# Two-layer decoder forward pass: conv mixer, FFNs, windowed attention with sinks

A Trainium2 kernel in Tile, and a series of changes to it. Each change is traced through the code, then its result is given.

The kernel carries 512 prompt columns and 8 sample columns (`T` = 520) through two layers, with features on partitions and the residual in `h[0]` to `h[7]`. Weight blocks arrive by `nc.sync.dma_start` in `raw`, are split by the scalar and vector engines into a high and a low F32R part, and `dense` or `products` runs three products per block into PSUM tiles of tags A, B and C, two banks each. `Norm` sums squares as each `h[m]` is finished; its `finish` turns the sums into a reciprocal root and broadcasts it by matmul through banks `"b"` and `"o"`. Attention works on 128 queries and one key head at a time, with the sample columns handled between the two pairs of key heads. Every tag of `acts` and `const` has one slot, which a tile takes at its first write once every access to the slot's earlier tile is done.

## The inputs

The reference program's inputs, by name, type and shape:

~~~text
x_prompt: float32 [1, 512, 1024]
x_sample: float32 [8, 1, 1024]
state_conv: float32 [1, 8, 2, 1024]
cache_k_win: float32 [8, 128, 4, 64]
cache_v_win: float32 [8, 128, 4, 64]
p_prompt: float32 [2, 1, 512, 256]
p_sample: float32 [2, 8, 1, 256]
norm_mix_g: float32 [2, 1024]
norm_ffn_g: float32 [2, 1024]
norm_ple_g: float32 [2, 1024]
kv_norm_g: float32 [1024]
final_norm_g: float32 [1024]
conv_w_in: float32 [1, 1024, 3072]
conv_w: float32 [1, 3, 1024]
conv_w_out: float32 [1, 1024, 1024]
w_k: float32 [1024, 256]
w_v: float32 [1024, 256]
w_q: float32 [1, 1024, 1024]
sinks: float32 [1, 16]
w_o: float32 [1, 1024, 1024]
ffn_w_gate: float32 [2, 1024, 2816]
ffn_w_up: float32 [2, 1024, 2816]
ffn_w_down: float32 [2, 2816, 1024]
ple_w_proj: float32 [2, 256, 1024]
ple_w_gate: float32 [2, 1024, 1024]
~~~

## The kernel

This version passes the check below.

~~~python
from contextlib import ExitStack
import numpy as np
import concourse.bacc as bacc
import concourse.bass as bass
import concourse.tile as tile
from concourse import mybir
from concourse.bass_utils import run_bass_kernel_spmd
F32 = mybir.dt.float32
F32R = mybir.dt.float32r
I32 = mybir.dt.int32
AF = mybir.ActivationFunctionType
ALU = mybir.AluOpType
AX = mybir.AxisListType
D = 1024
S = 512
NB = 8
T = S + NB
TH = T // 2
KD = D // 128
FF = 2816
MF = FF // 128
PLE = 256
KP = PLE // 128
HD = 64
NH = 16
NKV = 4
GR = NH // NKV
WIN = 128
PAST = 2048
ROT = 16
THETA = 500000.0
EPS = 1e-6
NEG = -1e30
N_MIX0, N_FFN0, N_PLE0, N_KV, N_MIX1, N_FFN1, N_PLE1, N_FIN = range(8)
def _program(nc, a, o):
    with tile.TileContext(nc) as tc, ExitStack() as ctx:
        cp = ctx.enter_context(tc.tile_pool(name="const", bufs=1))
        ap = ctx.enter_context(tc.tile_pool(name="acts", bufs=1))
        tp = ctx.enter_context(tc.tile_pool(name="temps", bufs=6))
        sp = ctx.enter_context(tc.tile_pool(name="small", bufs=4))
        wr = ctx.enter_context(tc.tile_pool(name="wraw", bufs=3))
        wp = ctx.enter_context(tc.tile_pool(name="wpair", bufs=4))
        pp = ctx.enter_context(tc.tile_pool(name="ps2", bufs=1, space=bass.MemoryType.PSUM))
        pq = ctx.enter_context(tc.tile_pool(name="ps1", bufs=1, space=bass.MemoryType.PSUM))
        V, A, G, TE = nc.vector, nc.scalar, nc.gpsimd, nc.tensor
        def const(name, shape):
            t = cp.tile(shape, F32, tag=name, name=name)
            G.dma_start(t, a[name])
            return t
        def temp(name, dt=F32, shape=None):
            return tp.tile(shape or [128, T], dt, tag="t", name=name)
        banks = {"tags": "ABC", "i": 0}
        def ps2(name):
            tags = banks["tags"]
            banks["i"] += 1
            return pp.tile([128, 2, 512], F32, tag=tags[banks["i"] % len(tags)], name=name)
        def ps1(name, shape=None):
            return pq.tile(shape or [128, 512], F32, tag="b", bufs=1, name=name)
        def halves(t):
            return t.rearrange("p (a c) -> p a c", a=2)
        gains = const("gains", [128, 8, KD])
        h = [cp.tile([128, T], F32, tag=f"h{k}", name=f"h{k}") for k in range(KD)]
        nc.sync.dma_start(h[0], a["xT"][:, 0, :])
        ones = cp.tile([128, 1], F32, tag="ones", name="ones")
        G.memset(ones, 1.0 / D)
        g8 = cp.tile([128, KD], F32, tag="g8", name="g8")
        V.tensor_scalar(g8, gains[:, N_MIX1, :], HD ** -0.5, None, ALU.mult)
        def gain(n, k):
            return g8[:, k:k + 1] if n == N_MIX1 else gains[:, n, k:k + 1]
        def slot(tag, shape, dt, name):
            return ap.tile(shape, dt, tag=tag, name=name)
        def xpair(i, name):
            t = slot(f"X{i}", [128, 2, T], F32R, name)
            return t[:, 0, :], t[:, 1, :]
        DTAGS = ["E2", "E3", "E4", "E5", "E0", "E1"] + [f"D{i}" for i in range(3, 11)]
        def dpairs(n, first, name):
            out, i = [], first
            while len(out) < n:
                tag = DTAGS[i]
                i += 1
                w = 1 if tag[0] == "E" else 2
                t = slot(tag, [128, w, 2, T], F32R, f"{name}{tag}")
                out += [(t[:, q, 0, :], t[:, q, 1, :]) for q in range(w)]
            return out[:n]
        def split_to(pair, src):
            A.copy(pair[0], src)
            V.tensor_tensor(pair[1], src, pair[0].bitcast(F32), ALU.subtract)
        def prep(pair, n, k):
            A.mul(pair[0], h[k], gain(n, k))
            V.scalar_tensor_tensor(pair[1], h[k], gain(n, k), pair[0].bitcast(F32), ALU.mult, ALU.subtract)
        def wsplit(w, name, step=8, dst=None):
            kt = w.shape[1]
            res = []
            for k0 in range(0, kt, step):
                n = min(step, kt - k0)
                raw = wr.tile([128, 8, 128], F32, tag="raw", name=f"{name}r{k0}")
                nc.sync.dma_start(raw[:, :n], w[:, k0:k0 + n, :])
                for q0 in range(0, n, 4):
                    q = min(4, n - q0)
                    if dst is None:
                        pr = wp.tile([128, 2, 4, 128], F32R, tag="pair", name=f"{name}p{k0 + q0}")
                    else:
                        pr = dst[:, :, k0 + q0:k0 + q0 + q]
                    A.copy(pr[:, 0, :q], raw[:, q0:q0 + q])
                    V.tensor_tensor(pr[:, 1, :q], raw[:, q0:q0 + q], pr[:, 0, :q].bitcast(F32), ALU.subtract)
                    res += [(pr[:, 0, i, :], pr[:, 1, i, :]) for i in range(q)]
            return res
        def dense(w, xs, name, mid=None, ws=None):
            ps = ps2(name)
            ws = ws or wsplit(w, name)
            n = len(ws)
            for k in range(n):
                if mid and k == 5:
                    mid()
                (wh, wl), (xh, xl) = ws[k], xs[k]
                for i, (l, r) in enumerate(((wh, xh), (wh, xl), (wl, xh))):
                    for c in range(2):
                        TE.matmul(ps[:, c, :TH], l, r[:, c * TH:(c + 1) * TH],
                                  start=(k == 0 and i == 0), stop=(k == n - 1 and i == 2))
            return ps[:, :, :TH]
        def products(ps, ws, xs, cols, mid=None):
            n = len(ws)
            for k in range(n):
                if mid and k == 5:
                    mid()
                (wh, wl), (xh, xl) = ws[k], xs[k]
                for i, (l, r) in enumerate(((wh, xh), (wh, xl), (wl, xh))):
                    TE.matmul(ps, l, r[:, cols], start=(k == 0 and i == 0), stop=(k == n - 1 and i == 2))
        class Norm:
            def __init__(self, name, cols=slice(0, T), tag="r"):
                self.name, self.cols, self.tag, self.n = name, cols, tag, 0
                self.w = cols.stop - cols.start
                self.acc = cp.tile([128, T], F32, tag="r2" if cols.start else "acc", name=f"acc{name}")
            def add(self, k):
                x, acc = h[k][:, self.cols], self.acc[:, :self.w]
                if self.n == 0:
                    A.activation(acc, x, AF.Square)
                else:
                    sq = temp(f"sq{self.name}{k}")[:, :self.w]
                    A.activation(sq, x, AF.Square)
                    V.tensor_tensor(acc, acc, sq, ALU.add)
                self.n += 1
            def finish(self):
                nm_, w = self.name, self.w
                q = 104 if w == T else 52
                nq = w // q
                ms = ps1(f"ms{nm_}", [128, 16])
                for c in range(nq):
                    TE.matmul(ms[:q, c:c + 1], self.acc[:, c * q:(c + 1) * q], ones, start=True, stop=True)
                x, yi, y, e = (sp.tile([128, 8], d, tag=f"n{i}", bufs=1, name=f"n{i}{nm_}")[:q, :nq]
                               for i, d in enumerate((F32, I32, F32, F32)))
                V.tensor_scalar(x, ms[:q, :nq], EPS, None, ALU.add)
                V.tensor_scalar(yi, x.bitcast(I32), 1, None, ALU.logical_shift_right)
                V.tensor_scalar(y.bitcast(I32), yi, -1.0, 1597463007.0, ALU.mult, ALU.add)
                for _ in range(3):
                    V.scalar_tensor_tensor(e, y, -0.5, y, ALU.mult, ALU.mult)
                    V.tensor_tensor(e, e, x, ALU.mult)
                    V.scalar_tensor_tensor(y, e, 1.5, y, ALU.add, ALU.mult)
                yr = sp.tile([128, 2, 8], F32R, tag="nr", bufs=1, name=f"nr{nm_}")
                V.tensor_copy(yr[:q, 0, :nq], y)
                V.tensor_tensor(yr[:q, 1, :nq], y, yr[:q, 0, :nq].bitcast(F32), ALU.subtract)
                r = self.r = cp.tile([128, T], F32, tag=self.tag, name=f"r{nm_}")
                n0 = min(nq, 4)
                for lo, hi, tag in ((0, n0, "o"), (n0, nq, "b")):
                    if lo == hi:
                        continue
                    ps = pq.tile([128, 512], F32, tag=tag, name=f"rb{nm_}{lo}")
                    for c in range(lo, hi):
                        for i in range(2):
                            TE.matmul(ps[:, (c - lo) * q:(c - lo + 1) * q],
                                      yr[:q, i, c:c + 1].broadcast_to([q, 128]), identr[:q, :q],
                                      start=(i == 0), stop=(i == 1))
                    A.copy(r[:, lo * q:hi * q], ps[:, :(hi - lo) * q])
        def resid(m, ps, norm, nid, pair):
            V.tensor_tensor(halves(h[m]), halves(h[m]), ps, ALU.add)
            after(m, norm, nid, pair)
        def after(m, norm, nids, pairs):
            norm.add(m)
            for nid, pr in zip(nids, pairs):
                prep(pr[m], nid, m)
        cx = [xpair(k, f"cx{k}") for k in range(KD)]
        nm = Norm("c")
        prep(cx[0], N_MIX0, 0)
        w00 = wsplit(a["w_in"][0], "w00", 4)
        for k in range(1, KD):
            nc.sync.dma_start(h[k], a["xT"][:, k, :])
        for k in range(1, KD):
            prep(cx[k], N_MIX0, k)
        ident = const("ident", [128, 128])
        identr = cp.tile([128, 128], F32R, tag="identr", name="identr")
        A.copy(identr, ident)
        convw = const("convw", [128, 3, KD])
        cstate = const("cstate", [128, KD, 2, NB])
        tabc = const("tabc", [128, T])
        tabs = const("tabs", [128, T])
        mask = const("mask", [128, 2 * WIN])
        sinkb = const("sinkb", [128, NH])
        sinkr = const("sinkr", [128, 1])
        for k in range(KD):
            nm.add(k)
        cs = cp.tile([128, KD, 2 + 2 * NB], F32, tag="cs", name="cs")
        G.tensor_copy(cs[:, :, 2 + NB:], cstate[:, :, 1, :])
        yx = dpairs(KD, 0, "y")
        for j in range(KD):
            pc = dense(a["w_in"][3 * j], cx, f"pc{j}", ws=w00 if j == 0 else None)
            px_ = dense(a["w_in"][3 * j + 1], cx, f"px{j}", nm.finish if j == 0 else None)
            if j == 0:
                r = nm.r
                r2 = cp.tile([128, T], F32, tag="r2", name="r2")
                V.tensor_tensor(r2, r, r, ALU.mult)
            u = temp(f"u{j}")
            V.tensor_tensor(halves(u), px_, halves(r2), ALU.mult)
            V.tensor_tensor(halves(u), pc, halves(u), ALU.mult)
            w = [convw[:, q, j:j + 1] for q in range(3)]
            c = temp(f"c{j}")
            A.mul(c, u, w[2])
            V.scalar_tensor_tensor(c[:, 1:S], u[:, 0:S - 1], w[1], c[:, 1:S], ALU.mult, ALU.add)
            V.scalar_tensor_tensor(c[:, 2:S], u[:, 0:S - 2], w[0], c[:, 2:S], ALU.mult, ALU.add)
            V.scalar_tensor_tensor(c[:, S:], cstate[:, j, 1, :], w[1], c[:, S:], ALU.mult, ALU.add)
            V.scalar_tensor_tensor(c[:, S:], cstate[:, j, 0, :], w[0], c[:, S:], ALU.mult, ALU.add)
            G.tensor_copy(cs[:, j, :2 + NB], u[:, S - 2:])
            V.tensor_tensor(c, c, r, ALU.mult)
            pb = dense(a["w_in"][3 * j + 2], cx, f"pb{j}")
            V.tensor_tensor(halves(c), pb, halves(c), ALU.mult)
            split_to(yx[j], c)
        nc.sync.dma_start(o["cs"], cs)
        def ffn(i, fx, nf):
            dp = slot("DP", [128, KP, 2, T], F32R, f"p{i}")
            pe = [(dp[:, q, 0, :], dp[:, q, 1, :]) for q in range(KP)]
            hid = dpairs(MF, 0, f"hid{i}")
            for m in range(MF):
                pg = dense(a["w_gate"][i, m], fx, f"g{i}{m}", nf.finish if m == 0 else None)
                t = temp(f"tg{i}{m}")
                V.tensor_tensor(halves(t), pg, halves(nf.r), ALU.mult)
                A.activation(t, t, AF.Silu)
                pu = dense(a["w_up"][i, m], fx, f"u{i}{m}")
                u = temp(f"tu{i}{m}")
                V.tensor_tensor(halves(u), pu, halves(nf.r), ALU.mult)
                V.tensor_tensor(u, t, u, ALU.mult)
                split_to(hid[m], u)
            for q in range(KP):
                pt = temp(f"pt{i}{q}")
                nc.sync.dma_start(pt, a["pT"][i, :, q, :])
                split_to(pe[q], pt)
            px = [xpair(k, f"px{i}{k}") for k in range(KD)]
            nq = Norm(f"q{i}")
            for m in range(KD):
                pd = dense(a["w_down"][i, m], hid, f"d{i}{m}")
                resid(m, pd, nq, ((N_PLE0, N_PLE1)[i],), (px,))
            return px, pe, nq
        fx = [xpair(k, f"fx0{k}") for k in range(KD)]
        nf = Norm("f0")
        for m in range(KD):
            po = dense(a["w_out"][m], yx, f"po{m}")
            resid(m, po, nf, (N_FFN0,), (fx,))
        px, pe, nq = ffn(0, fx, nf)
        kx, mx = dpairs(KD, 0, "kx"), dpairs(KD, 7, "mx")
        nk = Norm("k")
        for m in range(KD):
            pg = dense(a["w_pgate"][0, m], px, f"pg0{m}", nq.finish if m == 0 else None)
            t = temp(f"tq0{m}")
            V.tensor_tensor(halves(t), pg, halves(nq.r), ALU.mult)
            A.activation(t, t, AF.Sigmoid)
            pj = dense(a["w_proj"][0, m], pe, f"pj0{m}")
            V.tensor_tensor(halves(t), pj, halves(t), ALU.mult)
            V.tensor_tensor(h[m], h[m], t, ALU.add)
            after(m, nk, (N_KV, N_MIX1), (kx, mx))
        dp = slot("DP", [128, 2, T], F32, "rope")
        cr, sr = dp[:, 0, :], dp[:, 1, :]
        shuf = list(range(8, 16)) + list(range(0, 8)) + list(range(16, 32))
        ksm = cp.tile([128, 2, NB], F32, tag="ksm", name="ksm")
        vsm = cp.tile([128, 2, NB], F32, tag="vsm", name="vsm")
        qsm = cp.tile([128, 8, NB], F32, tag="qsm", name="qsm")
        def rope(ps, name, t=None):
            q = temp(f"{name}a")
            V.stream_shuffle(halves(q), ps, shuf)
            V.tensor_tensor(q, q, sr, ALU.mult)
            t = temp(f"{name}b") if t is None else t
            V.tensor_tensor(halves(t), ps, halves(cr), ALU.mult)
            V.tensor_tensor(t, t, q, ALU.add)
            return t
        def dup(dst, src, e):
            nc.sync.dma_start(dst[(1 - e) * HD:(2 - e) * HD].bitcast(F32), src[e * HD:(e + 1) * HD].bitcast(F32))
        def ksplit(p, tag, t):
            kt = slot(tag, [128, 2, 2, T], F32R, f"kk{p}")
            for e in range(2):
                rows = slice(e * HD, (e + 1) * HD)
                A.copy(kt[rows, e, 0], t[rows])
                V.tensor_tensor(kt[rows, e, 1], t[rows], kt[rows, e, 0].bitcast(F32), ALU.subtract)
                dup(kt[:, e], kt[:, e], e)
            return kt
        kt32 = []
        for p in range(2):
            pk = dense(a["w_k"][p], kx, f"k{p}", nk.finish if p == 0 else None)
            if p == 0:
                r = nk.r
                V.tensor_tensor(cr, tabc, r, ALU.mult)
                V.tensor_tensor(sr, tabs, r, ALU.mult)
            t = rope(pk, f"k{p}", cp.tile([128, T], F32, tag="k32", name="k32") if p else None)
            nc.sync.dma_start(o["kw"][:, p, :], t[:, S - WIN:])
            G.tensor_copy(ksm[:, p, :], t[:, S:])
            kt32.append(t)
        vt = []
        for p in range(2):
            pv = dense(a["w_v"][p], kx, f"v{p}")
            t = cp.tile([128, T], F32, tag="r2", name="vt1") if p else temp("vt0")
            V.tensor_tensor(halves(t), pv, halves(r), ALU.mult)
            nc.sync.dma_start(o["vw"][:, p, :], t[:, S - WIN:])
            G.tensor_copy(vsm[:, p, :], t[:, S:])
            vt.append(t)
        def vsplit(p, tag):
            vv = slot(tag, [128, 2, 4, 3, HD], F32R, f"vv{p}")
            G.memset(vv[:, :, :, 1, :].bitcast(F32), 0.0)
            ps = ps1(f"vps{p}", [128, 4, 2, HD])
            for n in range(4):
                TE.transpose(ps[:, n].rearrange("p e d -> p (e d)"), vt[p][:, n * 128:(n + 1) * 128], ident)
            A.copy(vv[:, 0, :, 0::2, :], ps)
            V.tensor_tensor(vv[:, 1, :, 0::2, :], ps, vv[:, 0, :, 0::2, :].bitcast(F32), ALU.subtract)
            return vv.rearrange("p x n e d -> p x n (e d)")
        vv0 = vsplit(0, "D9")
        kk0 = ksplit(0, "D8", kt32[0])
        qx = [None] * 8
        def qtile(t_):
            qx[t_] = q2 = slot(f"X{t_}", [128, 2, T], F32R, f"q{t_}")
            t = rope(dense(a["w_q"][t_], mx, f"q{t_}"), f"q{t_}")
            G.tensor_copy(qsm[:, t_, :], t[:, S:])
            lo = temp(f"qlo{t_}", F32R)
            for e in range(2):
                rows = slice(e * HD, (e + 1) * HD)
                A.copy(q2[rows, e], t[rows])
                V.tensor_tensor(lo[rows], t[rows], q2[rows, e].bitcast(F32), ALU.subtract)
                dup(q2[:, e], lo, e)
        def unit(p, n, e, kt, vv, po):
            nk_ = 1 if n == 0 else 2
            kc = slice(max(n - 1, 0) * 128, (n + 1) * 128)
            w = nk_ * 128
            nm_ = f"{p}{n}{e}"
            ps = pp.tile([128, 4, 256], F32, tag="C", name=f"s{nm_}")
            for j in range(4):
                for i in range(2):
                    TE.matmul(ps[:, j, :w], qx[4 * p + j][:, e, n * 128:(n + 1) * 128], kt[:, e, i, kc],
                              start=(i == 0), stop=(i == 1))
            P = slot(f"E{e}", [128, 4, 256], F32, f"P{nm_}")
            mxs = sp.tile([128, 4], F32, tag="mxs", name=f"mxs{nm_}")
            for j in range(4):
                V.tensor_tensor_reduce(P[:, j, :w], ps[:, j, :w], mask[:, 256 - w:], 1.0, -3e38,
                                       ALU.add, ALU.max, mxs[:, j:j + 1])
            sk = sinkb[:, 8 * p + 4 * e:8 * p + 4 * e + 4]
            V.tensor_tensor(mxs, mxs, sk, ALU.max)
            nmx = sp.tile([128, 4], F32, tag="nmx", name=f"nmx{nm_}")
            V.tensor_scalar(nmx, mxs, -1.0, None, ALU.mult)
            es = sp.tile([128, 4], F32, tag="es", name=f"es{nm_}")
            V.tensor_tensor(es, sk, mxs, ALU.subtract)
            A.activation(es, es, AF.Exp)
            sm = sp.tile([128, 4], F32, tag="sm", name=f"sm{nm_}")
            for j in range(4):
                A.activation(P[:, j, :w], P[:, j, :w], AF.Exp, bias=nmx[:, j:j + 1], accum_out=sm[:, j:j + 1])
            V.tensor_tensor(sm, sm, es, ALU.add)
            V.reciprocal(sm, sm)
            for j in range(4):
                V.tensor_scalar(P[:, j, :w], P[:, j, :w], sm[:, j:j + 1], None, ALU.mult)
            PT = [slot(f"E{2 + 2 * e + i}", [128, 2, 512], F32R, f"PT{nm_}{i}") for i in range(2)]
            for c in range(nk_):
                pt = ps1(f"pt{nm_}{c}")
                for j in range(4):
                    TE.transpose(pt[:, j * 128:(j + 1) * 128], P[:, j, c * 128:(c + 1) * 128], ident)
                A.copy(PT[0][:, c], pt)
                V.tensor_tensor(PT[1][:, c], pt, PT[0][:, c].bitcast(F32), ALU.subtract)
            for c in range(nk_):
                b = n - nk_ + 1 + c
                for i, (x, y) in enumerate(((0, 0), (0, 1), (1, 0))):
                    TE.matmul(po, vv[:, x, b, e * HD:e * HD + 128], PT[y][:, c],
                              start=(e == 0 and c == 0 and i == 0), stop=(e == 1 and c == nk_ - 1 and i == 2))
        def attn(p, kt, vv, oh, ol):
            for n in range(4):
                po = pq.tile([128, 512], F32, tag="o", bufs=1, name=f"av{p}{n}")
                for e in range(2):
                    unit(p, n, e, kt, vv, po)
                po = po.rearrange("p (j c) -> p j c", j=4)
                c = slice(n * 128, (n + 1) * 128)
                A.copy(oh[:, :, c], po)
                V.tensor_tensor(ol[:, :, c], po, oh[:, :, c].bitcast(F32), ALU.subtract)
        def otiles(p, th, tl):
            return slot(th, [128, 4, T], F32R, f"oh{p}"), slot(tl, [128, 4, T], F32R, f"ol{p}")
        for t_ in range(4):
            qtile(t_)
        banks["tags"] = "AB"
        o0 = otiles(0, "D3", "D10")
        attn(0, kk0, vv0, *o0)
        for t_ in range(4, 8):
            qtile(t_)
        kk1 = ksplit(1, "D4", kt32[1])
        vv1 = vsplit(1, "D5")
        ks = slot("D6", [128, 2, NB, WIN + 2], F32, "ks")
        for p in range(2):
            nc.sync.dma_start(ks[:, p, :, :WIN], a["kc"][:, p, :, :])
            G.tensor_copy(ks[:, p, :, WIN], ksm[:, p, :])
        vc = slot("D7", [128, NB, 256], F32, "vc")
        nc.sync.dma_start(vc, a["vc"])
        nc.sync.dma_start(o["kc"], ks[:, :, :, 1:WIN + 1])
        nc.sync.dma_start(o["vc"], vc[1:])
        o1 = otiles(1, "D8", "D9")
        psx = ps1("psx")
        for p in range(2):
            qe = slot(f"X{p}", [128, NB * 128], F32, f"qe{p}")
            G.memset(qe, 0.0)
            for j in range(4):
                for e in range(2):
                    rows = slice(e * HD, (e + 1) * HD)
                    c0 = 8 * p + 4 * e + j
                    G.tensor_copy(qe[rows, c0:c0 + 7 * 144 + 1:144], qsm[rows, 4 * p + j, :])
            for b in range(NB):
                TE.matmul(psx[:, :WIN + 1], qe[:, b * 128:(b + 1) * 128], ks[:, p, b, :WIN + 1],
                          start=(p == 0 and b == 0), stop=(p == 1 and b == NB - 1))
        mxs = sp.tile([128, 1], F32, tag="smx", name="smx")
        V.tensor_reduce(mxs, psx[:, :WIN + 1], AX.X, ALU.max)
        V.tensor_tensor(mxs, mxs, sinkr, ALU.max)
        nmx = sp.tile([128, 1], F32, tag="snm", name="snm")
        V.tensor_scalar(nmx, mxs, -1.0, None, ALU.mult)
        es = sp.tile([128, 1], F32, tag="ses", name="ses")
        A.activation(es, sinkr, AF.Exp, bias=nmx)
        sm = sp.tile([128, 1], F32, tag="ssm", name="ssm")
        P = slot("X2", [128, T], F32, "sP")
        A.activation(P[:, :WIN + 1], psx[:, :WIN + 1], AF.Exp, bias=nmx, accum_out=sm)
        V.tensor_tensor(sm, sm, es, ALU.add)
        V.reciprocal(sm, sm)
        V.tensor_scalar(P[:, :WIN + 1], P[:, :WIN + 1], sm, None, ALU.mult)
        pst = ps1("pst")
        TE.transpose(pst[:, :128], P[:, :128], ident)
        TE.matmul(pst[:, 128:256], P[:, WIN:WIN + 1].broadcast_to([128, 128]), ident, start=True, stop=True)
        pts = slot("X3", [128, 2, T], F32, "sPT")[:, 0, :]
        V.tensor_copy(pts[:, :256], pst[:, :256])
        pso = ps1("pso", [128, 2, NB, 8])
        sov = cp.tile([128, 2, NB, 8], F32, tag="so", name="so")
        for p in range(2):
            for b in range(NB):
                TE.matmul(pso[:, p, b, :], vc[:, b, p * 128:(p + 1) * 128],
                          pts[:, b * 16 + 8 * p:b * 16 + 8 * p + 8], start=True, stop=True)
            nw = pts[:, 128:256].rearrange("p (b c) -> p b c", b=NB)[:, :, 8 * p:8 * p + 8]
            V.tensor_tensor(sov[:, p], nw, vsm[:, p, :].unsqueeze(2).broadcast_to([128, NB, 8]), ALU.mult)
        V.tensor_tensor(sov, sov, pso, ALU.add)
        for p, (oh, ol) in enumerate((o0, o1)):
            for e in range(2):
                rows = slice(e * HD, (e + 1) * HD)
                src = sov[rows, p, :, 4 * e:4 * e + 4].rearrange("p b j -> p j b")
                A.copy(oh[rows, :, S:], src)
                V.tensor_tensor(ol[rows, :, S:], src, oh[rows, :, S:].bitcast(F32), ALU.subtract)
        attn(1, kk1, vv1, *o1)
        for m in range(KD):
            po = dense(a["w_o"][m, :, 0:4], [(o0[0][:, j], o0[1][:, j]) for j in range(4)], f"o0{m}")
            V.tensor_tensor(halves(h[m]), halves(h[m]), po, ALU.add)
        fx = [xpair(k, f"fx1{k}") for k in range(KD)]
        nf = Norm("f1")
        for m in range(KD):
            po = dense(a["w_o"][m, :, 4:8], [(o1[0][:, j], o1[1][:, j]) for j in range(4)], f"o1{m}")
            resid(m, po, nf, (N_FFN1,), (fx,))
        banks["tags"] = "ABC"
        px, pe, nq = ffn(1, fx, nf)
        wj = []
        for m in range(0, KD, 2):
            t = slot(DTAGS[m // 2], [128, 2, 2, KP, 128], F32R, f"wj{m}")
            for q in range(2):
                wsplit(a["w_proj"][1, m + q], f"wj{m + q}", dst=t[:, q])
                wj.append([(t[:, q, 0, k], t[:, q, 1, k]) for k in range(KP)])
        wg = [wsplit(a["w_pgate"][1, m], f"wg{m}") for m in range(2)]
        for m in range(2, KD):
            t = slot(f"D{1 + m}", [128, 2, KD, 128], F32R, f"wg{m}")
            wg.append([(t[:, 0, k], t[:, 1, k]) for k in range(KD)])
            wsplit(a["w_pgate"][1, m], f"wg{m}", dst=t)
        def out_y(ny):
            for k in range(KD):
                t = temp(f"y{k}{ny.name}")[:, :TH]
                V.scalar_tensor_tensor(t, h[k][:, ny.cols], gain(N_FIN, k), ny.r[:, :TH], ALU.mult, ALU.mult)
                nc.sync.dma_start(o["y"][:, k, ny.cols], t)
        def last(c, mid):
            cols = slice(c * TH, (c + 1) * TH)
            ny = Norm(f"y{c}", cols, "k32")
            for m in range(KD):
                ps = ps2(f"pg1{m}{c}")
                products(ps[:, 0, :TH], wg[m], px, cols, mid if m == 0 else None)
                t = temp(f"tq1{m}{c}")[:, :TH]
                V.tensor_tensor(t, ps[:, 0, :TH], nq.r[:, cols], ALU.mult)
                A.activation(t, t, AF.Sigmoid)
                products(ps[:, 1, :TH], wj[m], pe, cols)
                V.tensor_tensor(t, ps[:, 1, :TH], t, ALU.mult)
                V.tensor_tensor(h[m][:, cols], h[m][:, cols], t, ALU.add)
                ny.add(m)
            return ny
        ny0 = last(0, nq.finish)
        ny1 = last(1, lambda: (ny0.finish(), out_y(ny0)))
        ny1.finish()
        out_y(ny1)
_OUTS = {
    "y": (128, KD, T),
    "cs": (128, KD, 2 + 2 * NB),
    "kw": (128, 2, WIN + NB),
    "vw": (128, 2, WIN + NB),
    "kc": (128, 2, NB, WIN),
    "vc": (WIN - 1, NB, 256),
}
def _wtiles(w):
    kin, kout = w.shape[-2:]
    w = w.reshape(w.shape[:-2] + (kin // 128, 128, kout // 128, 128))
    n = w.ndim - 4
    return w.transpose(tuple(range(n)) + (n + 2, n + 1, n, n + 3))
def _fmajor(x):
    t, f = x.shape
    return x.reshape(t, f // 128, 128).transpose(2, 1, 0)
def _tables():
    half = ROT // 2
    inv = np.power(np.float64(THETA), -np.arange(half, dtype=np.float64) / half).astype(np.float32)
    pos = np.concatenate([np.arange(S), np.full(NB, PAST)]).astype(np.float32)
    ang = (pos[:, None] * inv[None, :]).astype(np.float64)
    cos, sin = np.cos(ang).astype(np.float32).T, np.sin(ang).astype(np.float32).T
    c = np.ones((128, T), np.float32)
    s = np.zeros((128, T), np.float32)
    for b in (0, HD):
        c[b:b + half], c[b + half:b + ROT] = cos, cos
        s[b:b + half], s[b + half:b + ROT] = -sin, sin
    q = np.arange(WIN)[:, None]
    k = np.arange(2 * WIN)[None, :]
    ok = (q + WIN - k >= 0) & (q + WIN - k <= WIN)
    return c, s, np.where(ok, 0.0, NEG).astype(np.float32)
def _layout(i):
    i = {k: np.asarray(v) for k, v in i.items()}
    r = {}
    r["xT"] = _fmajor(np.concatenate([i["x_prompt"][0], i["x_sample"][:, 0]], 0))
    r["pT"] = np.stack([_fmajor(np.concatenate([i["p_prompt"][l, 0], i["p_sample"][l, :, 0]], 0)) for l in range(2)])
    w_in = i["conv_w_in"][0].reshape(D, 3, KD, 128)[:, [1, 2, 0]]
    r["w_in"] = _wtiles(w_in.transpose(0, 2, 1, 3).reshape(D, 3 * D))
    r["w_out"] = _wtiles(i["conv_w_out"][0])
    r["w_gate"] = _wtiles(i["ffn_w_gate"])
    r["w_up"] = _wtiles(i["ffn_w_up"])
    r["w_down"] = _wtiles(i["ffn_w_down"])
    r["w_pgate"] = _wtiles(i["ple_w_gate"])
    r["w_proj"] = _wtiles(i["ple_w_proj"])
    r["w_k"] = _wtiles(i["w_k"])
    r["w_v"] = _wtiles(i["w_v"])
    wq = i["w_q"][0].reshape(D, 2, 2, GR, HD).transpose(0, 1, 3, 2, 4).reshape(D, D)
    r["w_q"] = _wtiles(wq)
    wo = i["w_o"][0].reshape(2, 2, GR, HD, D).transpose(0, 2, 1, 3, 4).reshape(D, D)
    r["w_o"] = _wtiles(wo)
    g = np.stack([i["norm_mix_g"][0], i["norm_ffn_g"][0], i["norm_ple_g"][0], i["kv_norm_g"],
                  i["norm_mix_g"][1], i["norm_ffn_g"][1], i["norm_ple_g"][1], i["final_norm_g"]])
    r["gains"] = g.reshape(8, KD, 128).transpose(2, 0, 1)
    r["convw"] = i["conv_w"][0].reshape(3, KD, 128).transpose(2, 0, 1)
    r["cstate"] = i["state_conv"][0].reshape(NB, 2, KD, 128).transpose(3, 2, 1, 0)
    r["kc"] = i["cache_k_win"].reshape(NB, WIN, 2, 128).transpose(3, 2, 0, 1)
    r["vc"] = i["cache_v_win"].reshape(NB, WIN, 256).transpose(1, 0, 2)
    r["sinkb"] = np.broadcast_to(i["sinks"][0], (128, NH))
    r["sinkr"] = np.tile(i["sinks"][0], NB).reshape(128, 1)
    r["ident"] = np.eye(128, dtype=np.float32)
    r["tabc"], r["tabs"], r["mask"] = _tables()
    return {k: np.ascontiguousarray(v) for k, v in r.items()}
def kernel(**inputs):
    arrays = _layout(inputs)
    nc = bacc.Bacc("TRN2", target_bir_lowering=False, num_devices=1)
    a = {k: nc.dram_tensor(f"in_{k}", v.shape, mybir.dt.from_np(v.dtype), kind="ExternalInput").ap()
         for k, v in arrays.items()}
    o = {k: nc.dram_tensor(f"out_{k}", s, F32, kind="ExternalOutput").ap() for k, s in _OUTS.items()}
    _program(nc, a, o)
    res = run_bass_kernel_spmd(nc, [{f"in_{k}": v for k, v in arrays.items()}], core_ids=[0]).results[0]
    res = {k: np.asarray(res[f"out_{k}"]) for k in _OUTS}
    y = res["y"].transpose(2, 1, 0).reshape(T, D)
    cs = res["cs"].transpose(2, 1, 0).reshape(2 + 2 * NB, D)
    kw = res["kw"].transpose(2, 1, 0).reshape(WIN + NB, NKV, HD)
    vw = res["vw"].transpose(2, 1, 0).reshape(WIN + NB, NKV, HD)
    ksw = res["kc"].transpose(2, 3, 1, 0).reshape(NB, WIN, NKV, HD)
    vsw = np.concatenate([res["vc"].transpose(1, 0, 2).reshape(NB, WIN - 1, NKV, HD), vw[WIN:][:, None]], 1)
    c = np.ascontiguousarray
    return (c(y[:S][None]), c(y[S:][:, None]), c(cs[:2][None, None]),
            c(np.stack([cs[2 + NB:], cs[2:2 + NB]], 1)[None]),
            c(kw[:WIN][None]), c(vw[:WIN][None]), c(ksw), c(vsw))
~~~

## The check

Each version is built for the chip and then run in the instruction-level simulator with its race detector on. The run must end, and the outputs must be finite and agree with the reference within bounds. A version can fail by a data race (a PSUM bank conflict among them), a semaphore race, a deadlock, NaN or inf, wrong values, a read of memory that it has not written, or a refusal by the build. The simulator fills memory that was never written with NaN and refuses most reads of bytes that still belong to an earlier tile. Tile gives a tile its slot at its first write; tiles of one tag take their slots in the order in which the code first writes them, while other ready work may be reordered; a deadlock over slots is found when the kernel is built.

## Change 1, to the kernel above

~~~diff
--- before.py
+++ after.py
@@ -395,11 +395,11 @@
         for p in range(2):
             nc.sync.dma_start(ks[:, p, :, :WIN], a["kc"][:, p, :, :])
             G.tensor_copy(ks[:, p, :, WIN], ksm[:, p, :])
-        vc = slot("D7", [128, NB, 256], F32, "vc")
+        vc = slot("DP", [128, NB, 256], F32, "vc")
         nc.sync.dma_start(vc, a["vc"])
         nc.sync.dma_start(o["kc"], ks[:, :, :, 1:WIN + 1])
         nc.sync.dma_start(o["vc"], vc[1:])
-        o1 = otiles(1, "D8", "D9")
+        o1 = otiles(1, "D5", "D6")
         psx = ps1("psx")
         for p in range(2):
             qe = slot(f"X{p}", [128, NB * 128], F32, f"qe{p}")
~~~

The change places `vc` in slot `DP` instead of `D7`, and the two tiles of `o1` in `D5` and `D6` instead of `D8` and `D9`. Two things are to be checked: whether the rope tables `cr` and `sr` in `DP` have had their last read before the DMA fills `vc`, and whether `vv1` in `D5` has had its last read before `oh1` is first written.

`cr` and `sr` lie in `DP` and are read by `rope`, the last time in `qtile(7)`, which the code runs before `nc.sync.dma_start(vc, a["vc"])`. `qtile` needs nothing from `vc`, so the slot is released and the DMA can proceed. `vc` takes 8 x 256 x 4 = 8192 bytes of the 8320 that `DP` already has.

`vsplit(1, "D5")` writes `vv1`. Its readers are the matmuls `TE.matmul(po, vv[:, x, b, e * HD:e * HD + 128], PT[y][:, c],` in `attn(1, kk1, vv1, *o1)`, the last for n = 3, e = 1. `oh1` is first written ahead of that call, by `A.copy(oh[rows, :, S:], src)`, and needs the single slot of `D5`. It therefore waits for all four n.

For n = 0 the matmuls fill `po`, tag `"o"`, `bufs=1`. Only `A.copy(oh[:, :, c], po)` and the subtraction after it empty that bank, and the copy writes `oh1`, which has no slot. So `po` for n = 1 gets no bank, the remaining reads of `vv1` never run, and `vv1` keeps `D5`. The circle is closed.

Verdict: it deadlocks.

Result: the version deadlocked.

~~~text
DeadlockException: Deadlock detected!
Tile oh1_8356 (needed by I-8438, InstTensorCopy from kernel.py::446) is waiting for a slot of tag 'D5' of pool 'acts' (bufs=1); all of that tag's slots are held by vv1_8338.
Tile av11_8533 (needed by I-8582, InstMatmult from kernel.py::372) is waiting for a slot of tag 'o' of pool 'ps1' (bufs=1); all of that tag's slots are held by av10_8442.
Tile s131_8810 (needed by I-8811, InstMatmult from kernel.py::341) is waiting for a slot of tag 'C' of pool 'ps2' (bufs=1); all of that tag's slots are held by s130_8756.
Tile pt1201_8686 (needed by I-8687, InstMatmult from kernel.py::366) is waiting for a slot of tag 'b' of pool 'ps1' (bufs=1); all of that tag's slots are held by pt1200_8679.
[cut]
~~~

## Change 2, to the kernel above

~~~diff
--- before.py
+++ after.py
@@ -456,40 +456,35 @@
             resid(m, po, nf, (N_FFN1,), (fx,))
         banks["tags"] = "ABC"
         px, pe, nq = ffn(1, fx, nf)
+        wg = []
+        for m in range(KD):
+            t = slot(f"D{3 + m}", [128, 2, KD, 128], F32R, f"wg{m}")
+            wg.append([(t[:, 0, k], t[:, 1, k]) for k in range(KD)])
+            wsplit(a["w_pgate"][1, m], f"wg{m}", dst=t)
         wj = []
         for m in range(0, KD, 2):
-            t = slot(DTAGS[m // 2], [128, 2, 2, KP, 128], F32R, f"wj{m}")
+            t = slot(f"E{m // 2}", [128, 2, 2, KP, 128], F32R, f"wj{m}")
             for q in range(2):
                 wsplit(a["w_proj"][1, m + q], f"wj{m + q}", dst=t[:, q])
                 wj.append([(t[:, q, 0, k], t[:, q, 1, k]) for k in range(KP)])
-        wg = [wsplit(a["w_pgate"][1, m], f"wg{m}") for m in range(2)]
-        for m in range(2, KD):
-            t = slot(f"D{1 + m}", [128, 2, KD, 128], F32R, f"wg{m}")
-            wg.append([(t[:, 0, k], t[:, 1, k]) for k in range(KD)])
-            wsplit(a["w_pgate"][1, m], f"wg{m}", dst=t)
-        def out_y(ny):
-            for k in range(KD):
-                t = temp(f"y{k}{ny.name}")[:, :TH]
-                V.scalar_tensor_tensor(t, h[k][:, ny.cols], gain(N_FIN, k), ny.r[:, :TH], ALU.mult, ALU.mult)
-                nc.sync.dma_start(o["y"][:, k, ny.cols], t)
-        def last(c, mid):
-            cols = slice(c * TH, (c + 1) * TH)
-            ny = Norm(f"y{c}", cols, "k32")
+        for cols in (slice(0, 312), slice(312, T)):
+            w = cols.stop - cols.start
+            ny = Norm(f"y{w}", cols, "k32")
             for m in range(KD):
-                ps = ps2(f"pg1{m}{c}")
-                products(ps[:, 0, :TH], wg[m], px, cols, mid if m == 0 else None)
-                t = temp(f"tq1{m}{c}")[:, :TH]
-                V.tensor_tensor(t, ps[:, 0, :TH], nq.r[:, cols], ALU.mult)
+                ps = ps2(f"pg1{m}{w}")
+                products(ps[:, 0, :w], wg[m], px, cols, nq.finish if m == 0 and cols.start == 0 else None)
+                t = temp(f"tq1{m}{w}")[:, :w]
+                V.tensor_tensor(t, ps[:, 0, :w], nq.r[:, cols], ALU.mult)
                 A.activation(t, t, AF.Sigmoid)
-                products(ps[:, 1, :TH], wj[m], pe, cols)
-                V.tensor_tensor(t, ps[:, 1, :TH], t, ALU.mult)
+                products(ps[:, 1, :w], wj[m], pe, cols)
+                V.tensor_tensor(t, ps[:, 1, :w], t, ALU.mult)
                 V.tensor_tensor(h[m][:, cols], h[m][:, cols], t, ALU.add)
                 ny.add(m)
-            return ny
-        ny0 = last(0, nq.finish)
-        ny1 = last(1, lambda: (ny0.finish(), out_y(ny0)))
-        ny1.finish()
-        out_y(ny1)
+            ny.finish()
+            for k in range(KD):
+                t = temp(f"y{k}{w}")[:, :w]
+                V.scalar_tensor_tensor(t, h[k][:, cols], gain(N_FIN, k), ny.r[:, :w], ALU.mult, ALU.mult)
+                nc.sync.dma_start(o["y"][:, k, cols], t)
 _OUTS = {
     "y": (128, KD, T),
     "cs": (128, KD, 2 + 2 * NB),
~~~

The change keeps all of `wg` in `D3` to `D10` and `wj` in `E0` to `E3`, and replaces `last` and `out_y` by a loop over 312 and 208 columns. Two things are to be checked: whether `finish` covers both widths exactly with `q = 52`, and whether `nq.r` stays intact until the second pass has read it.

`finish` sets `q = 104 if w == T else 52` and `nq = w // q`. For `slice(0, 312)` that gives 6 x 52 = 312, for `slice(312, T)` 4 x 52 = 208, with no column left over. The scratch tiles have 8 columns and `ms` has 16. With `n0 = min(nq, 4)`, bank `"o"` supplies columns 0 to 207 of `r`, and in the wide pass bank `"b"` supplies 208 to 311. These are exactly the columns of `ny.r[:, :w]` that are read.

`nq.finish` runs inside the first pass's m = 0 products and writes `nq.r` under tag `"r"`. Each pass reads it eight times. Both `ny` norms pass `"k32"`, so no later tile asks for `"r"`. In `"k32"`, `ksplit(1, "D4", kt32[1])` made the last read of the earlier tile, and the second `ny.r` follows the first one's eight output reads, which need no second-pass work.

The weights in `D3` to `D10` and `E0` to `E3` replace `hid`, last read by the final `w_down` product. Every wait ends.

Verdict: it passes the check.

Result: the version passed the check.

## Change 3, on top of change 2

~~~diff
--- before.py
+++ after.py
@@ -300,24 +300,18 @@
             nc.sync.dma_start(o["kw"][:, p, :], t[:, S - WIN:])
             G.tensor_copy(ksm[:, p, :], t[:, S:])
             kt32.append(t)
-        vt = []
+        vv = slot("D9", [128, 2, 2, 4, 128], F32R, "vv")
         for p in range(2):
             pv = dense(a["w_v"][p], kx, f"v{p}")
-            t = cp.tile([128, T], F32, tag="r2", name="vt1") if p else temp("vt0")
+            t = temp(f"vt{p}")
             V.tensor_tensor(halves(t), pv, halves(r), ALU.mult)
             nc.sync.dma_start(o["vw"][:, p, :], t[:, S - WIN:])
             G.tensor_copy(vsm[:, p, :], t[:, S:])
-            vt.append(t)
-        def vsplit(p, tag):
-            vv = slot(tag, [128, 2, 4, 3, HD], F32R, f"vv{p}")
-            G.memset(vv[:, :, :, 1, :].bitcast(F32), 0.0)
-            ps = ps1(f"vps{p}", [128, 4, 2, HD])
+            ps = ps1(f"vps{p}", [128, 4, 128])
             for n in range(4):
-                TE.transpose(ps[:, n].rearrange("p e d -> p (e d)"), vt[p][:, n * 128:(n + 1) * 128], ident)
-            A.copy(vv[:, 0, :, 0::2, :], ps)
-            V.tensor_tensor(vv[:, 1, :, 0::2, :], ps, vv[:, 0, :, 0::2, :].bitcast(F32), ALU.subtract)
-            return vv.rearrange("p x n e d -> p x n (e d)")
-        vv0 = vsplit(0, "D9")
+                TE.transpose(ps[:, n, :], t[:, n * 128:(n + 1) * 128], ident)
+            A.copy(vv[:, p, 0], ps)
+            V.tensor_tensor(vv[:, p, 1], ps, vv[:, p, 0].bitcast(F32), ALU.subtract)
         kk0 = ksplit(0, "D8", kt32[0])
         qx = [None] * 8
         def qtile(t_):
@@ -330,7 +324,7 @@
                 A.copy(q2[rows, e], t[rows])
                 V.tensor_tensor(lo[rows], t[rows], q2[rows, e].bitcast(F32), ALU.subtract)
                 dup(q2[:, e], lo, e)
-        def unit(p, n, e, kt, vv, po):
+        def unit(p, n, e, kt, po, rc):
             nk_ = 1 if n == 0 else 2
             kc = slice(max(n - 1, 0) * 128, (n + 1) * 128)
             w = nk_ * 128
@@ -356,9 +350,7 @@
             for j in range(4):
                 A.activation(P[:, j, :w], P[:, j, :w], AF.Exp, bias=nmx[:, j:j + 1], accum_out=sm[:, j:j + 1])
             V.tensor_tensor(sm, sm, es, ALU.add)
-            V.reciprocal(sm, sm)
-            for j in range(4):
-                V.tensor_scalar(P[:, j, :w], P[:, j, :w], sm[:, j:j + 1], None, ALU.mult)
+            V.reciprocal(rc[:, :, e], sm)
             PT = [slot(f"E{2 + 2 * e + i}", [128, 2, 512], F32R, f"PT{nm_}{i}") for i in range(2)]
             for c in range(nk_):
                 pt = ps1(f"pt{nm_}{c}")
@@ -366,40 +358,47 @@
                     TE.transpose(pt[:, j * 128:(j + 1) * 128], P[:, j, c * 128:(c + 1) * 128], ident)
                 A.copy(PT[0][:, c], pt)
                 V.tensor_tensor(PT[1][:, c], pt, PT[0][:, c].bitcast(F32), ALU.subtract)
-            for c in range(nk_):
-                b = n - nk_ + 1 + c
-                for i, (x, y) in enumerate(((0, 0), (0, 1), (1, 0))):
-                    TE.matmul(po, vv[:, x, b, e * HD:e * HD + 128], PT[y][:, c],
-                              start=(e == 0 and c == 0 and i == 0), stop=(e == 1 and c == nk_ - 1 and i == 2))
-        def attn(p, kt, vv, oh, ol):
+            for j in range(4):
+                for c in range(nk_):
+                    b = n - nk_ + 1 + c
+                    for i, (x, y) in enumerate(((0, 0), (0, 1), (1, 0))):
+                        TE.matmul(po[:, j, e], PT[x][:, c, j * 128:(j + 1) * 128],
+                                  vv[:, p, y, b, e * HD:(e + 1) * HD],
+                                  start=(c == 0 and i == 0), stop=(c == nk_ - 1 and i == 2))
+        def attn(p, kt, oh, ol):
             for n in range(4):
-                po = pq.tile([128, 512], F32, tag="o", bufs=1, name=f"av{p}{n}")
+                po = pq.tile([128, 4, 2, HD], F32, tag="o", bufs=1, name=f"po{p}{n}")
+                rc = sp.tile([128, 4, 2], F32, tag="rc", name=f"rc{p}{n}")
                 for e in range(2):
-                    unit(p, n, e, kt, vv, po)
-                po = po.rearrange("p (j c) -> p j c", j=4)
+                    unit(p, n, e, kt, po, rc)
+                on = cp.tile([128, 4, 2, HD], F32, tag="on", name=f"on{p}{n}")
+                V.tensor_tensor(on.rearrange("p j e d -> p (j e) d"), po.rearrange("p j e d -> p (j e) d"),
+                                rc.rearrange("p j e -> p (j e)").unsqueeze(2).broadcast_to([128, 8, HD]), ALU.mult)
+                ot = ps1(f"ot{p}{n}", [128, 4, 128])
+                for j in range(4):
+                    TE.transpose(ot[:, j], on[:, j].rearrange("p e d -> p (e d)"), ident)
                 c = slice(n * 128, (n + 1) * 128)
-                A.copy(oh[:, :, c], po)
-                V.tensor_tensor(ol[:, :, c], po, oh[:, :, c].bitcast(F32), ALU.subtract)
+                A.copy(oh[:, :, c], ot)
+                V.tensor_tensor(ol[:, :, c], ot, oh[:, :, c].bitcast(F32), ALU.subtract)
         def otiles(p, th, tl):
             return slot(th, [128, 4, T], F32R, f"oh{p}"), slot(tl, [128, 4, T], F32R, f"ol{p}")
         for t_ in range(4):
             qtile(t_)
         banks["tags"] = "AB"
         o0 = otiles(0, "D3", "D10")
-        attn(0, kk0, vv0, *o0)
+        attn(0, kk0, *o0)
         for t_ in range(4, 8):
             qtile(t_)
         kk1 = ksplit(1, "D4", kt32[1])
-        vv1 = vsplit(1, "D5")
-        ks = slot("D6", [128, 2, NB, WIN + 2], F32, "ks")
+        ks = slot("D7", [128, 2, NB, WIN + 2], F32, "ks")
         for p in range(2):
             nc.sync.dma_start(ks[:, p, :, :WIN], a["kc"][:, p, :, :])
             G.tensor_copy(ks[:, p, :, WIN], ksm[:, p, :])
-        vc = slot("D7", [128, NB, 256], F32, "vc")
+        vc = slot("DP", [128, NB, 256], F32, "vc")
         nc.sync.dma_start(vc, a["vc"])
         nc.sync.dma_start(o["kc"], ks[:, :, :, 1:WIN + 1])
         nc.sync.dma_start(o["vc"], vc[1:])
-        o1 = otiles(1, "D8", "D9")
+        o1 = otiles(1, "D5", "D6")
         psx = ps1("psx")
         for p in range(2):
             qe = slot(f"X{p}", [128, NB * 128], F32, f"qe{p}")
@@ -445,7 +444,7 @@
                 src = sov[rows, p, :, 4 * e:4 * e + 4].rearrange("p b j -> p j b")
                 A.copy(oh[rows, :, S:], src)
                 V.tensor_tensor(ol[rows, :, S:], src, oh[rows, :, S:].bitcast(F32), ALU.subtract)
-        attn(1, kk1, vv1, *o1)
+        attn(1, kk1, *o1)
         for m in range(KD):
             po = dense(a["w_o"][m, :, 0:4], [(o0[0][:, j], o0[1][:, j]) for j in range(4)], f"o0{m}")
             V.tensor_tensor(halves(h[m]), halves(h[m]), po, ALU.add)
~~~

The change accumulates attention output with queries on partitions, scales it by `rc`, transposes it back, and keeps both value pairs in one `vv`. Two things are to be checked: whether each `po[:, j, e]` group finishes before another `start=True` in its bank, and whether the tiles moved to `D5`, `D6`, `D7` and `DP` are first written only after the earlier tiles' last reads.

`po` is `[128, 4, 2, HD]`, 8 x 64 x 4 = 2048 bytes: one bank with eight groups. The loops run `j`, then `c`, then `i`, so one `po[:, j, e]` takes its 3 matmuls (n = 0) or 6, the `stop` included, before the next group's `start=True`. Accesses to one bank of a tile stay in code order. The Trainium skill's page "PSUM — Partial Sum Buffer" says that matmuls complete in program order and that such a start clears the bank's written bits, not its data. A finished group accumulates no more, so it loses nothing; e = 1 follows e = 0 likewise.

`dpairs(KD, 7, "mx")` occupies `D4` to `D7`, and `mx` is last read by the `w_q` product of `qtile(7)`; the rope tables in `DP` are last read there too. `ks` (`D7`), `vc` (`DP`), `oh1` (`D5`) and `ol1` (`D6`) are first written after it, and `qtile` needs none of them. `vv` holds both pairs in `D9`, 8192 of 8320 bytes, and no tile asks for `D9` before `ffn(1, fx, nf)`. Each slot is released in time.

Verdict: it passes the check.

Result: the version passed the check.

## Change 4, on top of change 3

~~~diff
--- before.py
+++ after.py
@@ -61,7 +61,7 @@
         gains = const("gains", [128, 8, KD])
         h = [cp.tile([128, T], F32, tag=f"h{k}", name=f"h{k}") for k in range(KD)]
         nc.sync.dma_start(h[0], a["xT"][:, 0, :])
-        ones = cp.tile([128, 1], F32, tag="ones", name="ones")
+        ones = cp.tile([128, 128], F32, tag="ones", name="ones")
         G.memset(ones, 1.0 / D)
         g8 = cp.tile([128, KD], F32, tag="g8", name="g8")
         V.tensor_scalar(g8, gains[:, N_MIX1, :], HD ** -0.5, None, ALU.mult)
@@ -127,10 +127,10 @@
                 for i, (l, r) in enumerate(((wh, xh), (wh, xl), (wl, xh))):
                     TE.matmul(ps, l, r[:, cols], start=(k == 0 and i == 0), stop=(k == n - 1 and i == 2))
         class Norm:
-            def __init__(self, name, cols=slice(0, T), tag="r"):
-                self.name, self.cols, self.tag, self.n = name, cols, tag, 0
+            def __init__(self, name, cols=slice(0, T)):
+                self.name, self.cols, self.n = name, cols, 0
                 self.w = cols.stop - cols.start
-                self.acc = cp.tile([128, T], F32, tag="r2" if cols.start else "acc", name=f"acc{name}")
+                self.acc = cp.tile([128, T], F32, tag="acc", name=f"acc{name}")
             def add(self, k):
                 x, acc = h[k][:, self.cols], self.acc[:, :self.w]
                 if self.n == 0:
@@ -146,7 +146,7 @@
                 nq = w // q
                 ms = ps1(f"ms{nm_}", [128, 16])
                 for c in range(nq):
-                    TE.matmul(ms[:q, c:c + 1], self.acc[:, c * q:(c + 1) * q], ones, start=True, stop=True)
+                    TE.matmul(ms[:q, c:c + 1], self.acc[:, c * q:(c + 1) * q], ones[:, :1], start=True, stop=True)
                 x, yi, y, e = (sp.tile([128, 8], d, tag=f"n{i}", bufs=1, name=f"n{i}{nm_}")[:q, :nq]
                                for i, d in enumerate((F32, I32, F32, F32)))
                 V.tensor_scalar(x, ms[:q, :nq], EPS, None, ALU.add)
@@ -159,7 +159,7 @@
                 yr = sp.tile([128, 2, 8], F32R, tag="nr", bufs=1, name=f"nr{nm_}")
                 V.tensor_copy(yr[:q, 0, :nq], y)
                 V.tensor_tensor(yr[:q, 1, :nq], y, yr[:q, 0, :nq].bitcast(F32), ALU.subtract)
-                r = self.r = cp.tile([128, T], F32, tag=self.tag, name=f"r{nm_}")
+                r = self.r = cp.tile([128, T], F32, tag="r", name=f"r{nm_}")
                 n0 = min(nq, 4)
                 for lo, hi, tag in ((0, n0, "o"), (n0, nq, "b")):
                     if lo == hi:
@@ -296,7 +296,7 @@
                 r = nk.r
                 V.tensor_tensor(cr, tabc, r, ALU.mult)
                 V.tensor_tensor(sr, tabs, r, ALU.mult)
-            t = rope(pk, f"k{p}", cp.tile([128, T], F32, tag="k32", name="k32") if p else None)
+            t = rope(pk, f"k{p}", cp.tile([128, T], F32, tag=f"k32{p}", name=f"k32{p}"))
             nc.sync.dma_start(o["kw"][:, p, :], t[:, S - WIN:])
             G.tensor_copy(ksm[:, p, :], t[:, S:])
             kt32.append(t)
@@ -468,7 +468,7 @@
                 wj.append([(t[:, q, 0, k], t[:, q, 1, k]) for k in range(KP)])
         for cols in (slice(0, 312), slice(312, T)):
             w = cols.stop - cols.start
-            ny = Norm(f"y{w}", cols, "k32")
+            ny = Norm(f"y{w}", cols)
             for m in range(KD):
                 ps = ps2(f"pg1{m}{w}")
                 products(ps[:, 0, :w], wg[m], px, cols, nq.finish if m == 0 and cols.start == 0 else None)
~~~

The change widens `ones` and slices its first column, gives each `k32` tile its own tag, and puts every norm's `acc` and `r` under `"acc"` and `"r"`. Two things are to be checked: whether all reads of `nq.r` can precede the first `ny.finish` write to tag `"r"`, and whether `accy312` has had its last read before `accy208` is first written.

Both passes read `nq.r[:, cols]`, and the second pass's `tq1` tiles follow the first pass's output tiles in tag `"t"`. Those output tiles read the first `ny.r`, which now waits for `nq.r` to leave the one slot of `"r"`: a circle, hence a deadlock. For `accy312`, the six `ms` matmuls of the first `finish` precede the second pass's `ny.add(m)` and need nothing from it, so that place holds.

Slots can be handed out only from pools that have their space, so space is met first. Per partition, tiles rounded up to 32 bytes, `acts` takes 14 x 4160 for X and E plus 9 x 8320 for D and `DP`: 133,120. `temps` takes 12,480, `small` 1,344, `wraw` 12,288. `const` had 35,712; `tag=f"k32{p}"` adds a tile of 2080 and `ones` adds 480: 38,272. The sum is 197,504.

The Trainium skill's page "SBUF — State Buffer" leaves 224 - 16 = 208 KiB, or 212,992 bytes, so no more than 15,488 remain. `wpair` needs 4 x 4096 = 16,384 and does not fit.

Verdict: the build refuses it.

Result: the version was refused by the build.

~~~text
ValueError: Not enough space for pool "wpair" with 16 kb per partition, max_allocated=0 in MemoryType.SB. There was 14.96875 kb per partition left
  Pool allocated at kernel.py:42
  line 555, in kernel: _program(nc, a, o)
  line 36, in _program: with tile.TileContext(nc) as tc, ExitStack() as ctx:
~~~

## Change 5, on top of change 3

~~~diff
--- before.py
+++ after.py
@@ -130,7 +130,7 @@
             def __init__(self, name, cols=slice(0, T), tag="r"):
                 self.name, self.cols, self.tag, self.n = name, cols, tag, 0
                 self.w = cols.stop - cols.start
-                self.acc = cp.tile([128, T], F32, tag="r2" if cols.start else "acc", name=f"acc{name}")
+                self.acc = cp.tile([128, T], F32, tag="acc", name=f"acc{name}")
             def add(self, k):
                 x, acc = h[k][:, self.cols], self.acc[:, :self.w]
                 if self.n == 0:
@@ -455,35 +455,40 @@
             resid(m, po, nf, (N_FFN1,), (fx,))
         banks["tags"] = "ABC"
         px, pe, nq = ffn(1, fx, nf)
-        wg = []
-        for m in range(KD):
-            t = slot(f"D{3 + m}", [128, 2, KD, 128], F32R, f"wg{m}")
-            wg.append([(t[:, 0, k], t[:, 1, k]) for k in range(KD)])
-            wsplit(a["w_pgate"][1, m], f"wg{m}", dst=t)
         wj = []
         for m in range(0, KD, 2):
-            t = slot(f"E{m // 2}", [128, 2, 2, KP, 128], F32R, f"wj{m}")
+            t = slot(DTAGS[m // 2], [128, 2, 2, KP, 128], F32R, f"wj{m}")
             for q in range(2):
                 wsplit(a["w_proj"][1, m + q], f"wj{m + q}", dst=t[:, q])
                 wj.append([(t[:, q, 0, k], t[:, q, 1, k]) for k in range(KP)])
-        for cols in (slice(0, 312), slice(312, T)):
-            w = cols.stop - cols.start
-            ny = Norm(f"y{w}", cols, "k32")
+        wg = [wsplit(a["w_pgate"][1, m], f"wg{m}") for m in range(2)]
+        for m in range(2, KD):
+            t = slot(f"D{1 + m}", [128, 2, KD, 128], F32R, f"wg{m}")
+            wg.append([(t[:, 0, k], t[:, 1, k]) for k in range(KD)])
+            wsplit(a["w_pgate"][1, m], f"wg{m}", dst=t)
+        def out_y(ny):
+            for k in range(KD):
+                t = temp(f"y{k}{ny.name}")[:, :TH]
+                V.scalar_tensor_tensor(t, h[k][:, ny.cols], gain(N_FIN, k), ny.r[:, :TH], ALU.mult, ALU.mult)
+                nc.sync.dma_start(o["y"][:, k, ny.cols], t)
+        def last(c, mid):
+            cols = slice(c * TH, (c + 1) * TH)
+            ny = Norm(f"y{c}", cols, "k32")
             for m in range(KD):
-                ps = ps2(f"pg1{m}{w}")
-                products(ps[:, 0, :w], wg[m], px, cols, nq.finish if m == 0 and cols.start == 0 else None)
-                t = temp(f"tq1{m}{w}")[:, :w]
-                V.tensor_tensor(t, ps[:, 0, :w], nq.r[:, cols], ALU.mult)
+                ps = ps2(f"pg1{m}{c}")
+                products(ps[:, 0, :TH], wg[m], px, cols, mid if m == 0 else None)
+                t = temp(f"tq1{m}{c}")[:, :TH]
+                V.tensor_tensor(t, ps[:, 0, :TH], nq.r[:, cols], ALU.mult)
                 A.activation(t, t, AF.Sigmoid)
-                products(ps[:, 1, :w], wj[m], pe, cols)
-                V.tensor_tensor(t, ps[:, 1, :w], t, ALU.mult)
+                products(ps[:, 1, :TH], wj[m], pe, cols)
+                V.tensor_tensor(t, ps[:, 1, :TH], t, ALU.mult)
                 V.tensor_tensor(h[m][:, cols], h[m][:, cols], t, ALU.add)
                 ny.add(m)
-            ny.finish()
-            for k in range(KD):
-                t = temp(f"y{k}{w}")[:, :w]
-                V.scalar_tensor_tensor(t, h[k][:, cols], gain(N_FIN, k), ny.r[:, :w], ALU.mult, ALU.mult)
-                nc.sync.dma_start(o["y"][:, k, cols], t)
+            return ny
+        ny0 = last(0, nq.finish)
+        ny1 = last(1, lambda: (ny0.finish(), out_y(ny0)))
+        ny1.finish()
+        out_y(ny1)
 _OUTS = {
     "y": (128, KD, T),
     "cs": (128, KD, 2 + 2 * NB),
~~~

The change restores `last` and `out_y` over two halves of `TH` columns with the earlier weight slots, and puts every norm's `acc` under tag `"acc"`. Two things are to be checked: whether `ny0.finish` reads its `acc` before `ny1.add` first writes the same slot, and whether the `"pair"` buffers keep `wg[0]` and `wg[1]` intact through both halves.

`ny0.finish` is passed as `mid` to `last(1, ...)` and called inside `products` at k = 5 of m = 0. Its five `ms` matmuls (260 / 52) are the last reads of `ny0.acc`. `ny1.add(m)` first writes the same slot at the end of that m = 0 step, after them. They need only `ny0`'s sums, `ones` and bank `"b"`, so the slot is released. `ny0.r` goes to `"k32"`, whose earlier tile `ksplit(1, "D4", kt32[1])` read last, so `out_y(ny0)` can fill its `temp` tiles, and `nq.r` stays alone in `"r"` for both halves.

`wsplit` without `dst` makes one `"pair"` tile per four blocks. `wg[0]` and `wg[1]` have 8 blocks each: 2 x 2 = 4 tiles, exactly the `bufs=4` of `wpair`. The later calls for m = 2 to 7 pass `dst=t`, and the `wj` calls before them also pass a `dst`, so no further `"pair"` tile is written. `wj` lies in `E2` to `E5` and the rest of `wg` in `D3` to `D8`, with no tag shared. All weights survive both halves.

Verdict: it passes the check.

Result: the version passed the check.

## Change 6, on top of change 3

~~~diff
--- before.py
+++ after.py
@@ -127,10 +127,10 @@
                 for i, (l, r) in enumerate(((wh, xh), (wh, xl), (wl, xh))):
                     TE.matmul(ps, l, r[:, cols], start=(k == 0 and i == 0), stop=(k == n - 1 and i == 2))
         class Norm:
-            def __init__(self, name, cols=slice(0, T), tag="r"):
-                self.name, self.cols, self.tag, self.n = name, cols, tag, 0
+            def __init__(self, name, cols=slice(0, T)):
+                self.name, self.cols, self.n = name, cols, 0
                 self.w = cols.stop - cols.start
-                self.acc = cp.tile([128, T], F32, tag="r2" if cols.start else "acc", name=f"acc{name}")
+                self.acc = cp.tile([128, T], F32, tag="acc", name=f"acc{name}")
             def add(self, k):
                 x, acc = h[k][:, self.cols], self.acc[:, :self.w]
                 if self.n == 0:
@@ -159,7 +159,7 @@
                 yr = sp.tile([128, 2, 8], F32R, tag="nr", bufs=1, name=f"nr{nm_}")
                 V.tensor_copy(yr[:q, 0, :nq], y)
                 V.tensor_tensor(yr[:q, 1, :nq], y, yr[:q, 0, :nq].bitcast(F32), ALU.subtract)
-                r = self.r = cp.tile([128, T], F32, tag=self.tag, name=f"r{nm_}")
+                r = self.r = cp.tile([128, T], F32, tag="r", name=f"r{nm_}")
                 n0 = min(nq, 4)
                 for lo, hi, tag in ((0, n0, "o"), (n0, nq, "b")):
                     if lo == hi:
@@ -468,7 +468,7 @@
                 wj.append([(t[:, q, 0, k], t[:, q, 1, k]) for k in range(KP)])
         for cols in (slice(0, 312), slice(312, T)):
             w = cols.stop - cols.start
-            ny = Norm(f"y{w}", cols, "k32")
+            ny = Norm(f"y{w}", cols)
             for m in range(KD):
                 ps = ps2(f"pg1{m}{w}")
                 products(ps[:, 0, :w], wg[m], px, cols, nq.finish if m == 0 and cols.start == 0 else None)
~~~

The change removes the `tag` argument of `Norm`, so that every norm's accumulator uses tag `"acc"` and every `r` uses tag `"r"`. Two things are to be checked: whether `accy312` has had its last read before `accy208` is first written, and whether every read of `nq.r`, the second pass's included, can precede the first `ny.finish` write to tag `"r"`.

`accy312` is summed by `ny.add(m)` for m = 0 to 7 and last read by the six `ms` matmuls of the first `ny.finish()`. `accy208` is first written by the second pass's `ny.add(0)`, later in the code, and the six matmuls need only the sums, `ones` and bank `"b"`. The slot of `"acc"` changes hands without a circle.

`nq.r` sits in the one slot of `"r"`. Its sixteen readers are `V.tensor_tensor(t, ps[:, 0, :w], nq.r[:, cols], ALU.mult)`, eight in each pass. The first `ny.finish` asks for the same slot with `A.copy(r[:, lo * q:hi * q], ps[:, :(hi - lo) * q])` and so waits for the eight of the second pass.

Those write `tq1` tiles of tag `"t"`, whose first writes keep code order behind the first pass's output tiles `temp(f"y{k}{w}")`. The output tiles read the first `ny.r`, which has no slot. Hence `ny.r` waits for `nq.r`, `nq.r` for the second pass, and the second pass for `ny.r`. Its products occupy A, B and C for m = 0, 1, 2; the fourth finds none free, and all stops.

Verdict: it deadlocks.

Result: the version deadlocked.

~~~text
DeadlockException: Deadlock detected!
Tile ry312_14185 (needed by I-14195, InstTensorCopy from kernel.py::173) is waiting for a slot of tag 'r' of pool 'const' (bufs=1); all of that tag's slots are held by rq1_13850.
Tile pg13208_14342 (needed by I-14343, InstMatmult from kernel.py::128) is waiting for a slot of tag 'A' of pool 'ps2' (bufs=1); all of that tag's slots are held by pg10208_14227.
Tile pg14208_14381 (needed by I-14382, InstMatmult from kernel.py::128) is waiting for a slot of tag 'B' of pool 'ps2' (bufs=1); all of that tag's slots are held by pg11208_14264.
Tile pg15208_14420 (needed by I-14421, InstMatmult from kernel.py::128) is waiting for a slot of tag 'C' of pool 'ps2' (bufs=1); all of that tag's slots are held by pg12208_14303.
[cut]
~~~

## Change 7, on top of change 3

~~~diff
--- before.py
+++ after.py
@@ -130,7 +130,7 @@
             def __init__(self, name, cols=slice(0, T), tag="r"):
                 self.name, self.cols, self.tag, self.n = name, cols, tag, 0
                 self.w = cols.stop - cols.start
-                self.acc = cp.tile([128, T], F32, tag="r2" if cols.start else "acc", name=f"acc{name}")
+                self.acc = cp.tile([128, T], F32, tag="acc", name=f"acc{name}")
             def add(self, k):
                 x, acc = h[k][:, self.cols], self.acc[:, :self.w]
                 if self.n == 0:
@@ -146,7 +146,7 @@
                 nq = w // q
                 ms = ps1(f"ms{nm_}", [128, 16])
                 for c in range(nq):
-                    TE.matmul(ms[:q, c:c + 1], self.acc[:, c * q:(c + 1) * q], ones, start=True, stop=True)
+                    TE.matmul(ms[:q, c:c + 1], self.acc[:, c * q:(c + 1) * q], ones[:, :1], start=True, stop=True)
                 x, yi, y, e = (sp.tile([128, 8], d, tag=f"n{i}", bufs=1, name=f"n{i}{nm_}")[:q, :nq]
                                for i, d in enumerate((F32, I32, F32, F32)))
                 V.tensor_scalar(x, ms[:q, :nq], EPS, None, ALU.add)
~~~

The change puts every norm's accumulator under tag `"acc"`, where the second column range used `"r2"`, and passes `ones[:, :1]` to the matmul in `finish`. Two things are to be checked: whether `accy312` has had its last read before `accy208` is first written, and whether `ones[:, :1]` has the shape that the output `ms[:q, c:c + 1]` requires.

The first pass's `ny.add(m)` writes and sums `accy312` for m = 0 to 7, and `ny.finish()` reads it in six matmuls of 52 columns into `ms`. The code issues them before the second pass, where `ny.add(0)` first writes `accy208` through `A.activation(acc, x, AF.Square)`. The one slot of `"acc"` passes on when the seven additions and six matmuls are done; these read `h`, `ones` and the sums and wait for nothing of the second pass. Before that, `nq.finish` read its own `acc` at k = 5 of m = 0, ahead of the first `ny.add(0)`.

`ones` is `[128, 1]`, so `ones[:, :1]` is the same single column. With `lhsT` of 128 x 52 the product is 52 x 1, which is `ms[:q, c:c + 1]`; for a norm over all 520 columns it is 104 x 1.

The `r` tiles are left alone: both `ny` norms still pass `"k32"`, so `nq.r` keeps tag `"r"` for all sixteen reads, and the first pass's output tiles get their `ny.r` without waiting for the second pass.

Verdict: it passes the check.

Result: the version passed the check.
